# A change to a kernel

A Trainium2 kernel in raw Bass. Each change is traced through the code before it is run; then its result is given, and at the end why.

## The inputs

From the reference program:

~~~python
D_MODEL = 1024
BATCH = 1
SEQ = 256
DEPTH = 2
GRID_W = 64
CTX_LEN = 256
N_MIXERS = 2
N_A = (DEPTH + 1) // 2
N_B = DEPTH // 2
D_MIX = D_MODEL
CHUNK = 128
CM_GROUPS = 8
CM_GROUP_DIM = D_MIX // CM_GROUPS
SSM_GROUP = 16
SSM_GROUPS = D_MIX // SSM_GROUP
SSM_STATE = 64
PEER_HEADS = 8
PEER_KEYS = 128
PEER_EXPERTS = PEER_KEYS * PEER_KEYS
PEER_TOPK = 16
PEER_DKEY = 512
PEER_DHALF = PEER_DKEY // 2
PEER_BLOCK = 128
N_MOD = 6
EPS = 1e-6
CHUNK_2 = 64
QBLOCK = 128
N_A_2 = DEPTH // 2
N_B_2 = DEPTH - N_A_2
FOX_HEADS = 16
FOX_HEAD_DIM = 64
FOX_WIDTH = FOX_HEADS * FOX_HEAD_DIM
MLA_HEADS = 16
MLA_NOPE = 128
MLA_ROPE = 64
MLA_V = 128
KV_LORA = 256
Q_LORA = 768
ROPE_THETA = 10000.0
D_FF = 2816
CONV_W = 3
_drawn_inputs = setup_inputs
def setup_inputs(seed=0):
    out = dict(first_inputs(seed))
    for name, value in second_inputs(seed + 1).items():
        if name != "x":
            out[name + "_2"] = value
    return out
def setup_inputs(seed=0):
    import zlib
    import numpy as np
    out = dict(_drawn_inputs(seed))
    spreads = {}
    factors = {'ctx': 8.0,
     'c_ctx': 8.0,
     'ada_b': 2.832,
     'norm1_g': 7.885,
     'norm2_g': 8.0,
     'final_g': 2.759,
     'cm_ln_g': 8.0,
     'cm_ln_b': 8.0,
     'cm_b_s': 8.0,
     'ssm_lam_re': 8.0,
     'ssm_lam_im': 3.269,
     'ssm_log_step': 4.484,
     'ssm_b_re': 4.671,
     'ssm_b_im': 4.797,
     'ssm_c_re': 4.796,
     'ssm_c_im': 4.724,
     'peer_w_q': 3.276,
     'peer_keys': 3.295,
     'peer_u': 3.658,
     'peer_v': 3.252,
     'fox_norm_2': 8.0,
     'kv_in_norm_2': 8.0,
     'kv_norm_2': 8.0,
     'mla_norm_2': 8.0,
     'q_norm_2': 8.0,
     'ffn_norm_2': 4.926,
     'ffn_conv_b_2': 8.0,
     'final_norm_2': 2.839}
    for name, (base, spread) in spreads.items():
        noise = np.random.default_rng([zlib.crc32(name.encode()), seed]).standard_normal(out[name].shape)
        drawn = base * np.exp(spread * noise) if base else spread * noise
        out[name] = __import__('jax').numpy.asarray(drawn.astype(out[name].dtype))
    for name, factor in factors.items():
        out[name] = (out[name] * factor).astype(out[name].dtype)
    return out
~~~

## The kernel

This version passes the check below. Parts that the changes do not touch are left out, as marked.

~~~python
import math
from contextlib import ExitStack
import numpy as np
import concourse.bass as bass
from concourse import mybir
ALU = mybir.AluOpType
ACT = mybir.ActivationFunctionType
F32 = mybir.dt.float32
U32 = mybir.dt.uint32
F22 = mybir.dt.float32r
HIGH = 0xFFFFF000
AX_X = mybir.AxisListType.X
ds = bass.ds
P = 128
D = 1024
KT = D // P
SEQ = 256
TOK = 2 * SEQ
# ... lines 19 to 21 left out
GRID_W = 64
BLK = 2048
COLS = BLK // KT
SLOTS = 4
HEADS, KEYS, TOPK, DHALF = 8, 128, 16, 256
EXPERTS = KEYS * KEYS
RING = 8
# ... lines 29 to 50 left out
    def __init__(self, sem, credit=0):
        self.sem, self.total, self.credit = sem, credit, credit
# ... lines 53 to 56 left out
class Chain:
    def __init__(self, sem):
        self.sem, self.n, self.it, self.per = sem, 0, None, 0
    def link(self, eng, ins):
        self.n += 1
        ins.then_inc(self.sem, 1)
        eng.wait_ge(self.sem, self.n if self.it is None else self.it * self.per + self.n)
    def enter(self, it, per):
        self.it, self.per, self.start = it, per, self.n
    def leave(self, rounds):
        assert self.n - self.start == self.per, (self.n - self.start, self.per)
        self.n = self.start + self.per * rounds
        self.it = None
# ... lines 70 to 72 left out
def program(nc, t):
    with ExitStack() as ctx:
# ... lines 75 to 86 left out
        HT = sb("HT", [P, KT, TOK])
# ... lines 88 to 90 left out
        with nc.sbuf_tensor("AR", [P, 30208], F32) as whole_arena:
# ... lines 92 to 94 left out
        XP = sb("XP", [P, 2, KT, SEQ], F22)
        GVP = sb("GVP", [P, 2, 2, SEQ], F22)
        PARTS_END = 6144 + 6 * BLK + 2 * KT * SEQ + 4 * SEQ
        PS = ctx.enter_context(nc.psum_tensor("PS", [P, 8, 512], F32))
# ... lines 99 to 107 left out
        def view(off, *dims):
            n = int(np.prod(dims))
            assert off + n <= 30208
            ap = AR[:, off:off + n]
            if len(dims) == 2:
                return ap.rearrange("p (a b) -> p a b", a=dims[0])
            if len(dims) == 3:
                return ap.rearrange("p (a b c) -> p a b c", a=dims[0], b=dims[1])
            if len(dims) == 4:
                return ap.rearrange("p (a b c d) -> p a b c d", a=dims[0], b=dims[1], c=dims[2])
            return ap
# ... lines 119 to 122 left out
        IOTA = CON[:, C_IOTA:C_IOTA + TOPK]
# ... lines 124 to 128 left out
        w_used = [sem(f"w_used{s}") for s in range(SLOTS)]
# ... lines 130 to 143 left out
        pool = Chain(sem("pool_chain"))
# ... lines 145 to 150 left out
        def load(slot, n, src, cols=BLK):
            sp.wait_ge(w_used[slot], n + 1)
# ... lines 153 to 155 left out
        def apart(eng):
            eng.sem_inc(parted, 1)
        def row(ap):
            return ap.partition_broadcast(P)
        def setup():
            in_sem, cs_done = sem("inputs_in"), sem("silu_done")
            CV = SM[:, 24:24 + 2 * KT].rearrange("p (k c) -> p k c", c=2)
            CS = SM[:, 44:44 + 2 * KT].rearrange("p (k c) -> p k c", c=2)
            xr = x_ready.plan(1)
            def sync():
                for one, n in [(one, 1) for one in w_used] + primed_sems:
                    sp.sem_inc(one, n)
                for signal in (sums_taken, u_used, v_used, y_taken, q_saved, s_saved):
# ... lines 169 to 196 left out
        def norm(src, tbs, gain=None, mod=None, dst=None, width=D, junk=None, out_ht=True, ht_off=0, grow=None, keep=False):
# ... lines 198 to 215 left out
            def act_():
# ... lines 217 to 229 left out
                for i, tb in enumerate(tbs):
                    for q in range(halves):
                        m = min(4, kt - 4 * q)
                        a.wait_ge(n_turned.sem, tu + i * halves + q + 1)
                        a.copy(HT[:, 4 * q:4 * q + m, ht_off + i * P:ht_off + (i + 1) * P],
                               PS[:, 4 + (i * halves + q) % 4, 0:m * P].rearrange("p (k t) -> p k t", k=m)).then_inc(n_ht.sem, 1)
            def dve_():
# ... lines 237 to 240 left out
                if mod:
                    for shift, scale in dict.fromkeys(mod):
                        sc = AR[:, scale:scale + D]
                        dve.link(v, v.scalar_tensor_tensor(sc, sc, 1.0, grow, ALU.add, ALU.mult))
                for i, tb in enumerate(tbs):
                    if not keep:
                        v.wait_ge(n_std.sem, sd + i + 1)
                        dve.link(v, v.reciprocal(RSTD[:, i:i + 1], STD[:, i:i + 1]))
                    mul = AR[:, mod[i][1]:mod[i][1] + D] if mod else grow
                    one = v.scalar_tensor_tensor(dst(tb), src(tb), RSTD[:, i:i + 1], mul, ALU.mult, ALU.mult)
                    if mod:
                        dve.link(v, one)
                        one = v.tensor_tensor(dst(tb), dst(tb), AR[:, mod[i][0]:mod[i][0] + D], ALU.add)
                    one.then_inc(n_h.sem, 1)
            def pe_():
                if not out_ht:
                    return
                for i, tb in enumerate(tbs):
                    pe.wait_ge(n_h.sem, hh + i + 1)
                    for q in range(halves):
# ... lines 261 to 263 left out
                        elif ht:
# ... lines 265 to 274 left out
        def turn(src, tbs, kt, ready, ready_at, dst):
# ... lines 276 to 288 left out
            def act_():
                for i, tb in enumerate(tbs):
                    for q in range(halves):
                        b = i * halves + q
                        a.wait_ge(n_turned.sem, tu + b + 1)
                        a.copy(dst(q, i), PS[:, 4 + b % 4, :].rearrange("p (k t) -> p k t", k=4)).then_inc(n_ht.sem, 1)
            return pe_, act_, ht + n * halves
        def linear(w, nblk, ntb, lhs, evac, unroll=4, ht_at=None, kt=KT):
            uw = take([nblk // unroll if s < unroll else 0 for s in range(SLOTS)])
            st = sums_taken.plan(nblk * ntb)
# ... lines 299 to 306 left out
            def pe_():
# ... lines 308 to 310 left out
                with pe.Fori(0, rounds) as r:
                    for s in range(unroll):
                        pe.wait_ge(w_full[s], (r + uw[s] + 1) * 16)
                        pe.wait_ge(sums_taken.sem, r * (unroll * ntb) + (st + (s - 1) * ntb))
                        for tb in range(ntb):
# ... lines 316 to 318 left out
                        mm.then_inc(w_used[s], 1)
            def take_round(eng, r):
                for s in range(unroll):
                    eng.wait_ge(w_used[s], r + uw[s] + 2)
                    for tb in range(ntb):
                        evac(r * unroll + s, tb, bank(s, tb)).then_inc(sums_taken.sem, 1)
            def take_sums(eng, chain=None, per=0, only=None):
# ... lines 326 to 328 left out
                with eng.Fori(0, rounds) as r:
                    if chain:
                        chain.enter(r, per)
                    take_round(eng, r)
                if chain:
                    chain.leave(rounds)
            return sync, pe_, take_sums, st + nblk * ntb
        def add_gated(gate_of, ntb, tmp, cols=COLS):
            def evac(blk, tb, sums):
# ... lines 338 to 341 left out
                dve.link(v, v.tensor_tensor(half, sums, AR[:, ds(blk * cols + gate_of(tb), cols)], ALU.mult))
# ... lines 343 to 351 left out
        def chunk_mixer(ht_at):
            Z = view(12288, 4, 2 * D)
            WS = view(20480, KT, P)
            BS = view(21504, KT)
# ... lines 356 to 369 left out
            turn_pe, turn_act, turn_end = turn(lambda tb: Z[:, tb, D:2 * D], range(4), KT, mixed, lambda i: 8 * (i + 1),
# ... lines 371 to 399 left out
            def dve_():
# ... lines 401 to 408 left out
                for tb in range(4):
                    zv = Z[:, tb, 0:D]
                    v.wait_ge(std_done, tb + 1)
                    dve.link(v, v.reciprocal(RV[:, tb:tb + 1], STDV[:, tb:tb + 1]))
                    dve.link(v, v.tensor_scalar(zv, zv, NMEAN[:, tb:tb + 1], RV[:, tb:tb + 1], ALU.add, ALU.mult))
                    dve.link(v, v.tensor_tensor(zv, zv, LNG, ALU.mult))
                    v.tensor_tensor(zv, zv, LNB, ALU.add).then_inc(v_done, 1)
                v.wait_ge(sums_taken.sem, in_end)
                for tb in range(4):
                    v.wait_ge(mix_done, tb + 1)
                    for h in range(KT):
# ... lines 420 to 424 left out
            def pe_():
                in_pe()
                pe.wait_ge(par_in, li + 64)
                for tb in range(4):
# ... lines 429 to 431 left out
                    for h in range(KT):
# ... lines 433 to 439 left out
        u_full = [sem(f"u_full{s}") for s in range(RING)]
        v_full = [sem(f"v_full{s}") for s in range(RING)]
        u_used, v_used = Signal(sem("u_used"), RING), Signal(sem("v_used"), RING)
        keys_in, q_saved = Signal(sem("keys_in")), Signal(sem("q_saved"), 2)
        q_sums = Signal(sem("q_sums"))
        s_sums, s_saved = Signal(sem("s_sums")), Signal(sem("s_saved"), 2)
        ids_ready, top_shift, exp_done = Signal(sem("ids_ready")), Signal(sem("top_shift")), Signal(sem("exp_done"))
# ... lines 447 to 449 left out
        def peer(layer, ntb, ht_at):
            T = ntb * P
            UB = view(12288, RING, D)
            VB = [view(i * D, D) for i in range(4)] + [view((6 + i) * D, D) for i in range(4)]
            KEY = view(20480, HEADS, 4, KEYS)
            QT = view(24576, 4, TOK)
# ... lines 456 to 458 left out
            OH = view(28416, 2, TOPK, TOPK)
            DIAG = view(4 * D, 4, P)
            YG = view(10 * D, D)
            at = 64
            TV, IXF, TAB, K12 = (SM[:, at + 32 * i:at + 32 * (i + 1)].rearrange("p (h k) -> p h k", h=2) for i in range(4))
            TI = SM[:, 192:224].bitcast(U32).rearrange("p (h k) -> p h k", h=2)
            TABU = SM[:, 224:256].bitcast(U32).rearrange("p (h k) -> p h k", h=2)
            TS, EX = view(28928, 4, TOPK), view(28992, 4, TOPK)
            TC = SM[:, 272:288].bitcast(U32)
            NTOP, SUM = view(29056, 4), view(29060, 4)
            RSUM = SM[:, 306:307]
            EX2 = view(4 * D + 640, TOPK)
            ACTV = SM[:, 308:372].rearrange("p (t k) -> p t k", t=4)
            GELU = SM[:, 372:436].rearrange("p (t k) -> p t k", t=4)
# ... lines 473 to 479 stand in the diff
            rb = ring_use[0]
            ring_use[0] += HEADS * per_slot
            uw = take([HEADS, HEADS, 0, 0])
            uu, vu = u_used.plan(rows_n), v_used.plan(rows_n)
            ki = keys_in.plan(16)
            q_first, qs_first = q_sums.plan(HEADS * 2 + 4), q_saved.plan(HEADS * 4 + 4)
            qm, qs = q_first + 4, qs_first + 4
            HALF = T // 2
            sm_, sv = s_sums.plan(n), s_saved.plan(n)
            ir, tsh, ed = ids_ready.plan(n), top_shift.plan(n), exp_done.plan(n)
            gd, wr, dr = gelu_done.plan(n), w_ready.plan(n), diag_ready.plan(rows_n)
            yt = y_taken.plan(n)
            hh = n_h.total
            st = sums_taken.total
            xr = x_ready.plan(1)
            H_ROWS = ntb * TOPK
            def sync():
                sp.wait_ge(n_h.sem, hh)
                sp.dma_start(KEY, t["peer_keys"][layer].rearrange("p h a b k -> p h (a b) k")).then_inc(keys_in.sem, 16)
# ... lines 499 to 504 stand in the diff
                        pe.wait_ge(w_full[j // 2], (h + uw[j // 2] + 1) * 16)
                    pe.wait_ge(q_saved.sem, h * 4 + (qs + j - 1))
# ... lines 507 to 515 stand in the diff
                        if part == 0 and j % 2 == 0:
                            pe.wait_ge(w_full[j // 2], (uw[j // 2] + 1) * 16)
                        pe.wait_ge(q_saved.sem, qs_first + part * 4 + j - 1)
                        for k in range(KT):
                            mm = pe.matmul(PS[:, j % 2, 0:HALF], W[:, j // 2, k * COLS + (j % 2) * P:k * COLS + (j % 2 + 1) * P],
                                           HT[:, k, part * HALF:(part + 1) * HALF], start=(k == 0), stop=(k == KT - 1))
                        mm.then_inc(w_used[j // 2] if part and j % 2 else q_sums.sem, 1)
                    pe.wait_ge(q_saved.sem, qs_first + part * 4 + 4)
                    key_scores(0, range(part * ntb // 2, (part + 1) * ntb // 2))
            def key_scores(h, tbs):
                for tb in tbs:
                    pe.wait_ge(s_saved.sem, h * ntb + (sv + tb - 1))
                    for half in range(2):
                        for c in range(2):
                            mm = pe.matmul(PS[:, 2 + tb % 2, half * KEYS:(half + 1) * KEYS],
                                           QT[:, half * 2 + c, tb * P:(tb + 1) * P],
# ... lines 532 to 540 stand in the diff
                        i = tb * TOPK + k
                        pe.wait_ge(diag_ready.sem, h * H_ROWS + (dr + i + 1))
                        pe.wait_ge(v_full[i % RING], (h * per_slot + (rb + i // RING + 1)) * 16)
                        for c in range(2):
# ... lines 545 to 566 stand in the diff
                        if part and j % 2:
                            a.wait_ge(w_used[j // 2], uw[j // 2] + 2)
                        else:
                            a.wait_ge(q_sums.sem, q_first + (4 + j // 2 if part else j) + 1)
                        a.copy(QT[:, j, part * HALF:(part + 1) * HALF], PS[:, j % 2, 0:HALF]).then_inc(q_saved.sem, 1)
                    save_scores(0, range(part * ntb // 2, (part + 1) * ntb // 2))
# ... lines 573 to 603 stand in the diff
                for j in range(m):
                    last = v.max(vals[j][:, 0:8], src[j])
                dve.link(v, last)
                apart(v)
                for j in range(m):
                    v.max_index(ix[j][:, 0:8], vals[j][:, 0:8], src[j])
                    last = v.match_replace(scratch[j], vals[j][:, 0:8], src[j], NEG)
                dve.link(v, last)
                apart(v)
                for j in range(m):
                    last = v.max(vals[j][:, 8:16], scratch[j])
                dve.link(v, last)
                apart(v)
                for j in range(m):
                    last = v.max_index(ix[j][:, 8:16], vals[j][:, 8:16], scratch[j])
                dve.link(v, last)
            def choose(h, tb):
                v.wait_ge(s_saved.sem, h * ntb + (sv + tb + 1))
# ... lines 622 to 624 left out
                dve.link(v, v.tensor_tensor(CAND.rearrange("p (a b) -> p a b", a=TOPK),
                                            TV[:, 0, :].unsqueeze(2).to_broadcast([P, TOPK, TOPK]),
                                            TV[:, 1, :].unsqueeze(1).to_broadcast([P, TOPK, TOPK]), ALU.add))
# ... lines 628 to 630 left out
                dve.link(v, v.tensor_scalar(TABU[:, 1, :], TC, 15, None, ALU.bitwise_and))
                dve.link(v, v.tensor_copy(TAB, TABU))
                flat = OH.rearrange("p h k j -> p (h k) j")
                dve.link(v, v.tensor_tensor(flat, TAB.rearrange("p h k -> p (h k)").unsqueeze(2).to_broadcast([P, 2 * TOPK, TOPK]),
                                            IOTA.unsqueeze(1).to_broadcast([P, 2 * TOPK, TOPK]), ALU.is_equal))
                dve.link(v, v.tensor_tensor(OH, OH, IXF.unsqueeze(2).to_broadcast([P, 2, TOPK, TOPK]), ALU.mult))
                dve.link(v, v.tensor_reduce(K12.rearrange("p h k -> p (h k)"), flat, AX_X, ALU.add))
                dve.link(v, v.scalar_tensor_tensor(EX2, K12[:, 0, :], float(KEYS), K12[:, 1, :], ALU.mult, ALU.add))
                v.tensor_scalar(IDS[:, tb, :], EX2, float(layer * EXPERTS), None, ALU.add).then_inc(ids_ready.sem, 1)
            def gates(h, tb):
                v.wait_ge(exp_done.sem, h * ntb + (ed + tb + 1))
                dve.link(v, v.reciprocal(RSUM, SUM[:, tb:tb + 1]))
                dve.link(v, v.tensor_scalar(GATE[:, tb, :], EX[:, tb, :], RSUM, None, ALU.mult))
            def add_rows(m):
                h, tb = m
                v.wait_ge(v_used.sem, h * H_ROWS + (vu + (tb + 1) * TOPK))
                gate = MODX[5] if tb < 2 else MODC[5]
                sums = PS[:, 4 + (tb % 2) * 2:6 + (tb % 2) * 2, :].rearrange("p a b -> p (a b)")
                dve.link(v, v.tensor_tensor(YG, sums, gate, ALU.mult))
                v.tensor_tensor(XA[:, tb, :], XA[:, tb, :], YG, ALU.add).then_inc(y_taken.sem, 1)
            def dve_head(h, more, before=True):
                for tb in range(ntb):
                    for k in range(TOPK):
                        i = tb * TOPK + k
                        v.wait_ge(u_full[i % RING], (h * per_slot + (rb + i // RING + 1)) * 16)
                        v.tensor_tensor_reduce(UB[:, i % RING, :], UB[:, i % RING, :], H[:, tb, :], 1.0, 0.0,
                                               ALU.mult, ALU.add, ACTV[:, tb, k:k + 1]).then_inc(u_used.sem, 1)
                    if tb:
                        add_rows((h, tb - 1))
                    elif before:
                        add_rows((h - 1, ntb - 1))
                        gates(h, ntb - 1)
                    v.wait_ge(gelu_done.sem, h * ntb + (gd + tb + 1))
                    v.tensor_tensor(WGT[:, tb, :], GELU[:, tb, :], GATE[:, tb, :], ALU.mult).then_inc(w_ready.sem, 1)
                    if more:
                        if tb:
                            gates(h + 1, tb - 1)
                        choose(h + 1, tb)
            LINKS = 15
            def dve_():
                v.wait_ge(n_h.sem, hh)
                for tb in range(ntb):
                    choose(0, tb)
                    gates(0, tb)
                dve_head(0, True, before=False)
                with v.Fori(1, HEADS - 1) as h:
                    dve.enter(h - 1, ntb * (LINKS + 2 + 1))
                    dve_head(h, True)
                    dve.leave(HEADS - 2)
                dve_head(HEADS - 1, False)
# ... lines 681 to 709 stand in the diff
        A8S = SM[:, 192:320].rearrange("p (r g) -> p r g", r=2)
        mats_stored = Signal(sem("mats_stored"))
        def front(cs_done, CS, load_x):
            at = [N_MOD * DEPTH * D]
            def new(*dims):
                ap = view(at[0], *dims)
                at[0] += int(np.prod(dims))
                return ap
            small = [0]
            HF = HT[:, :, :].rearrange("p k t -> p (k t)")
            def tiny(*dims):
                n = int(np.prod(dims))
                ap = HF[:, small[0]:small[0] + n]
                small[0] += n
                return ap.rearrange("p (a b) -> p a b", a=dims[0]) if len(dims) == 2 else ap.rearrange("p (a b c) -> p a b c", a=dims[0], b=dims[1])
            G_ = GROUPS
            LR, LI, LOGS, STEP, E, MAG, TH, K, RED, SN, CS_, A_R, A_I, DEN, X1, X2, CO_R, CO_I = (tiny(1, G_) for _ in range(18))
            BR, BI, CR, CI, BBR, BBI = (new(G_, GDIM) for _ in range(6))
            T1, T2 = new(G_, GDIM), new(G_, GDIM)
            PR, PI = new(T8 + 1, G_), new(T8 + 1, G_)
            INR, INI, OUTR, OUTI = (new(T8, G_) for _ in range(4))
# ... lines 731 to 796 left out
            def act_():
# ... lines 798 to 805 left out
                with a.Fori(0, NCH) as c:
                    a.wait_ge(ev_added, 1 + c)
                    for j in range(PER):
                        s, n = slot_use(c, j)
                        a.wait_ge(w_used[s], n + 2)
                        a.copy(EV[:, j * COLS:(j + 1) * COLS], PS[0:2, 6 + j % 2, 0:COLS]).then_inc(ev_saved, 1)
                    a.wait_ge(mt_sums, 1 + c + 1)
                    a.wait_ge(mt_out, 1 + c * 16)
                    a.copy(MT.rearrange("p (b g) x -> p b (g x)", b=4), PS[:, 0:4, :]).then_inc(mt_saved, 1)
                    a.wait_ge(k_sums, 1 + c + 1)
                    a.wait_ge(k_out, 1 + c * N_K)
                    a.copy(KS, PS[:, 4, 0:2 * P].rearrange("p (g d x) -> p g d x", g=CG, d=2)).then_inc(k_saved, 1)
# ... lines 818 to 826 left out
            def dve_():
                L = lambda ins: dve.link(v, ins)
# ... lines 829 to 900 left out
                with v.Fori(0, NCH) as c:
                    dve.enter(c, 9)
# ... lines 903 to 924 left out
                    dve.leave(NCH)
            def pe_():
                pe.wait_ge(cs_done, 1)
                with pe.Fori(0, NCH) as c:
                    for j in range(PER):
# ... lines 930 to 932 left out
                        for k in range(KT):
                            mm = pe.matmul(PS[0:2, 6 + j % 2, 0:COLS], CS[:, k, :], W[:, s, k * COLS:(k + 1) * COLS],
                                           start=(k == 0), stop=(k == KT - 1))
                        mm.then_inc(w_used[s], 1)
# ... lines 937 to 950 left out
        def ssm(ht_at):
# ... lines 952 to 984 left out
            def to_h(blk, tb, sums):
                return a.copy(H[:, tb, ds(blk * COLS, COLS)], sums)
            in_sync, in_pe, in_take, in_end = linear(t["ssm_w_in"], 4, 4, lambda k, tb: HT[:, k, tb * P:(tb + 1) * P], to_h, ht_at=ht_at)
            turn_pe, turn_act, turn_end = turn(lambda tb: VAL[:, tb, :], range(2), KT, z_done, lambda i: i + 1,
# ... lines 989 to 994 left out
            def lag_rows(eng, c, u, d, dst, full):
                for s in range(T8):
                    at = d * LAGS + s * GDIM
                    eng.dma_start(dst[u][s * GDIM:(s + 1) * GDIM], lag_scr[:, ds(c * CG, CG), at:at + P]).then_inc(full[u], 16)
            def pool_():
                g.wait_ge(v_sums, 2 + NCH)
                with g.Fori(0, ROUNDS) as r:
                    for u in range(2):
                        g.wait_ge(y_sums, r * 2 + (1 + u))
                        apart(g)
# ... lines 1005 to 1043 left out
            def pe_():
                in_pe()
                def turn_inputs(c, u):
                    pe.wait_ge(uc_cut, c + 1)
                    pe.wait_ge(ut_saved, 1 + c)
                    apart(pe)
# ... lines 1050 to 1062 left out
                def state_round(r, more):
                    for u in range(2):
                        states(r * 2 + u, r, u)
                        if more or u == 0:
# ... lines 1067 to 1087 left out
                with pe.Fori(0, NW // 4) as r:
                    for s in range(4):
                        pe.wait_ge(w_full[s], (r + uw[s] + 1) * 16)
                        pe.wait_ge(sums_taken.sem, r * 8 + (st + (s // 2 - 1) * 4))
                        for tb in range(2):
                            for k in range(KT):
                                mm = pe.matmul(PS[:, s, tb * COLS:(tb + 1) * COLS], HT[:, k, tb * P:(tb + 1) * P],
                                               W[:, s, k * COLS:(k + 1) * COLS], start=(k == 0), stop=(k == KT - 1))
                        mm.then_inc(w_used[s], 1)
            def act_():
                in_take(a)
                def cut_inputs(c, r, u):
                    a.wait_ge(uc_in[u], r * 16 + 16)
                    a.wait_ge(ut_sums, 1 + c)
                    a.copy(UCG[u].rearrange("k g (s c) -> k g s c", s=T8), UC[u].rearrange("k s (g c) -> k g s c", g=CG)).then_inc(uc_cut, 1)
                def save_round(r, more):
                    for u in range(2):
# ... lines 1105 to 1108 left out
                        a.copy(UTST[u], PS[:, 4 + 3 * u, :].rearrange("p (g k) -> p g k", g=CG)).then_inc(ut_saved, 1)
                        if u == 0:
                            cut_inputs(c + 1, r, 1)
                        elif more:
                            cut_inputs(c + 1, r + 1, 0)
                        a.wait_ge(v_sums, 2 + c + 1)
                        for x in range(2):
                            ins = a.copy(V[0:64, :, x, ds(c * CG, CG)].rearrange("p k g -> p g k"), parts(u)[0:64, :, x, :])
# ... lines 1117 to 1122 left out
                with a.Fori(1, NBLK - 1) as j:
                    for h in range(2):
                        a.wait_ge(whole[h], j + 1)
                    a.copy(V[:, ds(j, 1)].rearrange("p a r g -> p (a r) g"), STATE_).then_inc(placed, 1)
                a.wait_ge(placed, NBLK - 1)
                def cut_states(c, u):
                    a.wait_ge(y_sums, 1 + c)
                    a.copy(UTLS[u], UTL[:, ds(c * CG, CG), :]).then_inc(hst_done, 1)
# ... lines 1131 to 1133 left out
                    a.copy(HST[u][0:64], fwd).then_inc(hst_done, 1)
                    a.copy(HST[u][64:P][:, :, :, ::-1], bwd).then_inc(hst_done, 1)
                def save_y(c, r, u):
                    a.wait_ge(y_sums, 2 + c + 1)
                    a.wait_ge(y_out[u], 1 + r * 16)
                    a.copy(YC[u].rearrange("k t (g x) -> k g t x", g=CG)[:, :, ::-1, :],
# ... lines 1140 to 1152 left out
                with a.Fori(0, NW // 4) as r:
                    for s in (1, 3):
                        a.wait_ge(w_used[s], r + uw[s] + 2)
                        a.wait_ge(sums_taken.sem, r * 8 + (st + (s // 2) * 4))
                        a.activation(SG, PS[:, s, :].rearrange("p (t c) -> p t c", t=2), ACT.Sigmoid).then_inc(sg_done, 1)
            def dve_():
# ... lines 1159 to 1198 left out
                for tb in range(2):
                    dve.link(v, v.tensor_tensor(H[:, tb, :], H[:, tb, :], DROW, ALU.mult))
                    v.tensor_tensor(Y[:, tb, :], Y[:, tb, :], H[:, tb, :], ALU.add).then_inc(y_done, 1)
                with v.Fori(0, NW // 4) as r:
                    dve.enter(r, 8)
                    for s in (1, 3):
                        v.wait_ge(sg_done, r * 2 + (s // 2 + 1))
                        v.wait_ge(w_used[s - 1], r + uw[s - 1] + 2)
                        for tb in range(2):
# ... lines 1208 to 1210 left out
                            dve.link(v, v.tensor_tensor(x, PS[:, s - 1, tb * COLS:(tb + 1) * COLS], SG[:, tb, :], ALU.mult))
                            dve.link(v, v.tensor_tensor(x, x, AR[:, ds(col + 2 * D, COLS)], ALU.mult))
                            v.tensor_tensor(dst, dst, x, ALU.add).then_inc(sums_taken.sem, 2)
                    dve.leave(NW // 4)
# ... lines 1215 to 1221 left out
        def fox(ht_at):
# ... lines 1223 to 1229 left out
            FW = view(8192, KT, FOX_H)
# ... lines 1231 to 1241 left out
            turn_pe, turn_act, turn_end = turn(lambda tb: O[:, tb, :], range(2), KT, o_taken, lambda i: 1 + 4 * PAIRS,
# ... lines 1243 to 1258 left out
            def pe_():
                def project(r, s):
# ... lines 1261 to 1263 left out
                    for part in range(2):
                        for k in range(KT):
                            mm = pe.matmul(PS[:, s, part * SEQ:(part + 1) * SEQ], W[:, s, k * COLS + part * P:k * COLS + (part + 1) * P],
                                           HT[:, k, 0:SEQ], start=(k == 0), stop=(k == KT - 1))
                    mm.then_inc(w_used[s], 1)
                    if s == 0:
                        pe.wait_ge(w_full[2], (r + uw[2] + 1) * 16)
                        pe.wait_ge(v_saved, r)
                        for tb in range(2):
                            for k in range(KT):
                                mm = pe.matmul(PS[:, 2, tb * COLS:(tb + 1) * COLS], HT[:, k, tb * P:(tb + 1) * P],
                                               W[:, 2, k * COLS:(k + 1) * COLS], start=(k == 0), stop=(k == KT - 1))
                        mm.then_inc(w_used[2], 1)
                def scores(r, s):
# ... lines 1278 to 1307 left out
                def pe_round(r, more):
                    for s in range(2):
                        scores(r, s)
                        if s == 0:
                            project(r, 1)
                        elif more:
# ... lines 1314 to 1318 left out
                for tb in range(2):
                    for k in range(KT):
                        mm = pe.matmul(PS[:, 7, tb * FOX_H:(tb + 1) * FOX_H], HT[:, k, tb * P:(tb + 1) * P], FW[:, k, :],
                                       start=(k == 0), stop=(k == KT - 1))
# ... lines 1323 to 1329 left out
            def act_():
                def save(r, s):
                    a.wait_ge(w_used[s], r + uw[s] + 2)
                    a.activation(QP[:, s, :], PS[:, s, 0:SEQ], ACT.Copy, scale=FOX_D ** -0.5).then_inc(qk_saved, 1)
                    a.copy(KP[:, s, :], PS[:, s, SEQ:2 * SEQ]).then_inc(qk_saved, 1)
                    if s == 0:
                        a.wait_ge(w_used[2], r + uw[2] + 2)
                        a.copy(VT[:, :, ds(r * COLS, COLS)], PS[:, 2, :].rearrange("p (t c) -> p t c", t=2)).then_inc(v_saved, 1)
# ... lines 1338 to 1346 left out
                def save_turned(r, s):
                    j = r * 2 + s
                    for i in range(2):
                        a.wait_ge(pt_sums, 1 + j * 2 + (i + 1))
                        a.copy(PTB[:, i, :], PS[:, 5 + i, 0:SCORES]).then_inc(pt_saved, 1)
                def act_round(r, more):
                    for s in range(2):
# ... lines 1354 to 1356 left out
                        elif more:
# ... lines 1358 to 1368 left out
            def dve_():
# ... lines 1370 to 1375 left out
                def pair(j, more):
# ... lines 1377 to 1435 left out
        def ffn(layer, ht_at):
# ... lines 1437 to 1455 left out
            def sync():
                sp.wait_ge(x_ready.sem, xr)
                sp.dma_start(CW, t["ffn_conv"][layer]).then_inc(cw_in, 16)
                def fetch(s, c, first=False):
                    if first:
                        load(s, uw[s], t[names[s]][c])
                    else:
                        sp.wait_ge(split_done, split_at(s, c - 1))
                        sp.dma_start(W[:, s, :], wblock(t[names[s]], c)).then_inc(w_full[s], 16)
# ... lines 1465 to 1478 left out
            def pe_():
                def project(c):
                    for s in range(2):
# ... lines 1482 to 1488 left out
                        mm.then_inc(w_used[s], 1)
                def output(c, start, stop):
# ... lines 1491 to 1499 left out
                    mm.then_inc(w_used[2], 1)
# ... lines 1501 to 1509 left out
            def act_():
                def save_high(s, c):
                    a.wait_ge(masked, split_at(s, c))
                    a.copy(WP[:, s, 0, :], WT).then_inc(high_done, 1)
                def chunk(c, more):
                    a.wait_ge(cw_ready, c0 + c + 1)
                    a.wait_ge(conv_done, 1 + c0 + c)
                    for s in range(2):
                        a.wait_ge(w_used[s], c + uw[s] + 2)
                        for m in range(2):
                            i = s * 2 + m
                            src = PS[:, 4 + s, m * SEQ:(m + 1) * SEQ]
                            a.copy(U[:, i, 2:SEQ + 2], src).then_inc(u_saved, 1)
# ... lines 1523 to 1537 left out
            def dve_():
# ... lines 1539 to 1543 left out
                def split_block(s, c):
                    v.wait_ge(w_full[s], (c + uw[s] + 1) * 16)
                    v.wait_ge(w_used[s], c + (uw[s] + 1))
# ... lines 1547 to 1578 left out
                v.wait_ge(w_used[2], uw[2] + FFC + 1)
# ... lines 1580 to 1589 left out
        def rope(dst, src, t1, t2, done):
# ... lines 1591 to 1596 left out
            return v.tensor_tensor(dst[:, 1, :], t1[:, 1, :], t2[:, 1, :], ALU.add).then_inc(done, 1)
        def mla_down(ht_at):
# ... lines 1599 to 1607 left out
            def pe_():
                pe.wait_ge(n_ht.sem, ht_at)
                pe.wait_ge(sums_taken.sem, st)
                for b in range(n_blk):
# ... lines 1612 to 1621 left out
                    mm.then_inc(w_used[s], 1)
            def act_():
                for b in range(n_blk):
                    s = b % SLOTS
                    a.wait_ge(w_used[s], uw[s] + b // SLOTS + 2)
                    sums = PS[:, b, :].rearrange("p (t c) -> p t c", t=2)
                    dst = H[:, 0:2, b * COLS:(b + 1) * COLS] if b < n_blk - 2 else H[:, 2:4, 0:KVL] if b == n_blk - 2 else RAW
                    a.copy(dst, sums).then_inc(saved, 1)
# ... lines 1630 to 1634 left out
        def mla(ht_at):
# ... lines 1636 to 1663 left out
            def pe_():
                def project(r):
                    for u in range(UNITS):
# ... lines 1667 to 1671 left out
                        if u < 3:
# ... lines 1673 to 1676 left out
                            mm.then_inc(w_used[s], 1)
# ... lines 1678 to 1684 left out
                        else:
# ... lines 1686 to 1689 left out
                            mm.then_inc(p_sums if tb == 0 else w_used[s], 1)
                def scores(r):
# ... lines 1692 to 1726 left out
            def act_():
                def save(r):
                    for u in range(UNITS):
                        if u < 3:
                            a.wait_ge(w_used[u], r + (uw[u] + 2))
                        elif u < 6:
                            a.wait_ge(p_sums, r * 3 + (u - 2))
                        else:
                            a.wait_ge(w_used[3], r + (uw[3] + 2))
# ... lines 1736 to 1755 left out
                def save_turned(r):
                    for i in range(G4):
                        a.wait_ge(pt_sums, BY_HEAD + 1 + r * G4 + (i + 1))
                        a.copy(PTB[:, i, :], PS[:, i, 0:SCORES]).then_inc(pt_saved, 1)
# ... lines 1760 to 1854 left out
        def _(eng):
# ... lines 1856 to 1859 left out
        def _(eng):
# ... lines 1861 to 1864 left out
        def _(eng):
# ... lines 1866 to 1869 left out
        def _(eng):
# ... lines 1871 to 1874 left out
        def _(eng):
# ... lines 1876 to 1885 left out
def constants():
    rows = np.repeat(np.arange(SEQ // GRID_W, dtype=np.float32), GRID_W)
# ... lines 1888 to 1964 left out
~~~

## The check

Each version is built for the chip and then run in the instruction-level simulator with its race detector on. The run must end, and the outputs must be finite and agree with the reference within bounds. A version can fail by a data race, a semaphore race, a deadlock, NaN or inf, wrong values, a read of memory that it has not written, or a refusal by the build. The simulator fills memory that was never written with NaN and refuses most reads of bytes that still belong to an earlier tile.

## Change 1, to the kernel above

~~~diff
--- before.py
+++ after.py
@@ -473,7 +473,7 @@
             GATE = SM[:, 436:500].rearrange("p (t k) -> p t k", t=4)
             WGT = GELU
             IDS = view(4 * D + 512, 4, TOPK).bitcast(U32)
-            IDP = view(4 * D + 576, 4, TOPK).bitcast(U32)
+            IDP = view(4 * D + 704, 2, 4, TOPK).bitcast(U32)
             n = HEADS * ntb
             rows_n = n * TOPK
             per_slot = ntb * TOPK // RING
@@ -499,6 +499,11 @@
                 with sp.Fori(0, HEADS) as h:
                     for s in range(2):
                         load(s, h + uw[s], wblock(t[f"peer_w_q{layer}"], h * 2 + s))
+            SPREAD = H_ROWS - 8
+            def projected(rows):
+                return min(4 * KT, -(-rows * 4 * KT // SPREAD))
+            def saved_at(j):
+                return next(i for i in range(H_ROWS) if projected(i + 1) >= (j + 1) * KT) + 5
             def queries(h):
                 for j in range(4):
                     if j % 2 == 0:
@@ -507,9 +512,9 @@
                     for k in range(KT):
                         mm = pe.matmul(PS[:, j % 2, 0:T], W[:, j // 2, k * COLS + (j % 2) * P:k * COLS + (j % 2 + 1) * P],
                                        HT[:, k, 0:T], start=(k == 0), stop=(k == KT - 1))
-                    mm.then_inc(w_used[j // 2] if j % 2 else q_sums.sem, 1)
-                pe.wait_ge(q_saved.sem, h * 4 + (qs + 4))
-                key_scores(h, range(ntb))
+                        if k == KT - 1:
+                            mm.then_inc(w_used[j // 2] if j % 2 else q_sums.sem, 1)
+                        yield
             def first_queries():
                 for part in range(2):
                     for j in range(4):
@@ -532,9 +537,12 @@
                                            KEY[:, ds(h, 1), half * 2 + c, :].rearrange("p a k -> p (a k)"),
                                            start=(c == 0), stop=(c == 1))
                     mm.then_inc(s_sums.sem, 1)
-            def pe_head(h, more):
-                if more:
-                    queries(h + 1)
+            def pe_head(h, scores, ahead):
+                if scores:
+                    pe.wait_ge(q_saved.sem, (h + 1) * 4 + (qs + 4))
+                    key_scores(h + 1, range(ntb))
+                left = queries(h + 2) if ahead else iter(())
+                done = 0
                 for tb in range(ntb):
                     pe.wait_ge(y_taken.sem, h * ntb + (yt + tb - 1))
                     for k in range(TOPK):
@@ -545,22 +553,27 @@
                             mm = pe.matmul(PS[:, 4 + (tb % 2) * 2 + c, :], DIAG[:, k % 4, :], VB[i % RING][:, c * 512:(c + 1) * 512],
                                            start=(k == 0), stop=(k == TOPK - 1))
                         mm.then_inc(v_used.sem, 1)
+                        while done < projected(i + 1):
+                            next(left, None)
+                            done += 1
+                next(left, None)
             def pe_():
                 pe.wait_ge(n_ht.sem, ht_at)
                 pe.wait_ge(sums_taken.sem, st)
                 pe.wait_ge(keys_in.sem, ki + 16)
                 first_queries()
-                with pe.Fori(0, HEADS - 1) as h:
-                    pe_head(h, True)
-                pe_head(HEADS - 1, False)
-            def save_queries(h):
-                for j in range(4):
-                    if j % 2:
-                        a.wait_ge(w_used[j // 2], h + (uw[j // 2] + 2))
-                    else:
-                        a.wait_ge(q_sums.sem, h * 2 + (qm + j // 2 + 1))
-                    a.copy(QT[:, j, 0:T], PS[:, j % 2, 0:T]).then_inc(q_saved.sem, 1)
-                save_scores(h, range(ntb))
+                for _ in queries(1):
+                    pass
+                with pe.Fori(0, HEADS - 2) as h:
+                    pe_head(h, True, True)
+                pe_head(HEADS - 2, True, False)
+                pe_head(HEADS - 1, False, False)
+            def save_query(h, j):
+                if j % 2:
+                    a.wait_ge(w_used[j // 2], h + (uw[j // 2] + 2))
+                else:
+                    a.wait_ge(q_sums.sem, h * 2 + (qm + j // 2 + 1))
+                a.copy(QT[:, j, 0:T], PS[:, j % 2, 0:T]).then_inc(q_saved.sem, 1)
             def save_first_queries():
                 for part in range(2):
                     for j in range(4):
@@ -573,31 +586,37 @@
             def save_scores(h, tbs):
                 for tb in tbs:
                     a.wait_ge(s_sums.sem, h * ntb + (sm_ + tb + 1))
-                    a.wait_ge(ids_ready.sem, h * ntb + (ir + tb + 1 - ntb) if not isinstance(h, int) else ir)
+                    a.wait_ge(ids_ready.sem, ir if isinstance(h, int) and h == 0 else h * ntb + (ir + tb + 1 - ntb))
                     a.copy(S[:, tb], PS[:, 2 + tb % 2, 0:2 * KEYS].rearrange("p (h k) -> p h k", h=2)).then_inc(s_saved.sem, 1)
             def exps(h, tb):
                 a.wait_ge(top_shift.sem, h * ntb + (tsh + tb + 1))
                 a.activation(EX[:, tb, :], TS[:, tb, :], ACT.Exp, bias=NTOP[:, tb:tb + 1], accum_out=SUM[:, tb:tb + 1]).then_inc(exp_done.sem, 1)
-            def act_head(h, more):
-                if more:
-                    save_queries(h + 1)
+            def act_head(h, scores, ahead):
+                if scores:
+                    save_scores(h + 1, range(ntb))
                 for tb in range(ntb):
                     a.wait_ge(u_used.sem, h * H_ROWS + (uu + (tb + 1) * TOPK))
                     a.activation(GELU[:, tb, :], ACTV[:, tb, :], ACT.Gelu_apprx_tanh).then_inc(gelu_done.sem, 1)
                     a.wait_ge(w_ready.sem, h * ntb + (wr + tb + 1))
                     for k in range(TOPK):
+                        for j in range(4):
+                            if ahead and saved_at(j) == tb * TOPK + k:
+                                save_query(h + 2, j)
                         a.wait_ge(v_used.sem, h * H_ROWS + (vu + tb * TOPK + k - 3))
                         a.mul(DIAG[:, k % 4, :], IDENT, WGT[:, tb, k:k + 1]).then_inc(diag_ready.sem, 1)
-                    if more:
+                    if scores:
                         exps(h + 1, tb)
             def act_():
                 a.wait_ge(n_h.sem, hh)
                 save_first_queries()
+                for j in range(4):
+                    save_query(1, j)
                 for tb in range(ntb):
                     exps(0, tb)
-                with a.Fori(0, HEADS - 1) as h:
-                    act_head(h, True)
-                act_head(HEADS - 1, False)
+                with a.Fori(0, HEADS - 2) as h:
+                    act_head(h, True, True)
+                act_head(HEADS - 2, True, False)
+                act_head(HEADS - 1, False, False)
             def best16(vals, ix, src, scratch):
                 m = len(src)
                 apart(v)
@@ -681,29 +700,40 @@
                 add_rows((HEADS - 1, ntb - 1))
                 v.wait_ge(y_taken.sem, yt + n)
                 v.memset(SM[:, 500:501], 0.0).then_inc(x_ready.sem, 1)
-            def pool_head(h):
-                def fetch(tb, k, table, ring, full, used):
-                    i = tb * TOPK + k
-                    g.wait_ge(used[0].sem, h * H_ROWS + (used[1] + i + 1 - RING))
-                    apart(g)
-                    g.indirect_dma_start(out=ring[i % RING], out_offset=None, in_=table,
-                                         in_offset=bass.IndirectOffsetOnAxis(ap=IDP[:, tb, k:k + 1], axis=0)).then_inc(full[i % RING], 16)
-                ub = [UB[:, i, :] for i in range(RING)]
-                for tb in range(ntb + 1):
-                    if tb < ntb:
-                        g.wait_ge(ids_ready.sem, h * ntb + (ir + tb + 1))
-                        apart(g)
-                        pool.link(g, g.tensor_copy(IDP[:, tb, :], IDS[:, tb, :]))
+            ub = [UB[:, i, :] for i in range(RING)]
+            def fetch(h, odd, i, table, ring, full, used):
+                tb, k = divmod(i, TOPK)
+                g.wait_ge(used[0].sem, h * H_ROWS + (used[1] + i + 1 - RING))
+                apart(g)
+                g.indirect_dma_start(out=ring[i % RING], out_offset=None, in_=table,
+                                     in_offset=bass.IndirectOffsetOnAxis(ap=IDP[:, odd, tb, k:k + 1], axis=0)).then_inc(full[i % RING], 16)
+            def take_ids(h, odd, tb):
+                g.wait_ge(ids_ready.sem, h * ntb + (ir + tb + 1))
+                apart(g)
+                pool.link(g, g.tensor_copy(IDP[:, odd, tb, :], IDS[:, tb, :]))
+            def fetch_u(h, odd, i):
+                fetch(h, odd, i, t["peer_u"], ub, u_full, (u_used, uu))
+            def fetch_v(h, odd, i):
+                fetch(h, odd, i, t["peer_v"], VB, v_full, (v_used, vu))
+            def pool_head(h, odd, before=True):
+                for tb in range(ntb):
+                    take_ids(h, odd, tb)
                     for k in range(TOPK):
-                        if tb < ntb:
-                            fetch(tb, k, t["peer_u"], ub, u_full, (u_used, uu))
+                        fetch_u(h, odd, tb * TOPK + k)
                         if tb:
-                            fetch(tb - 1, k, t["peer_v"], VB, v_full, (v_used, vu))
+                            fetch_v(h, odd, (tb - 1) * TOPK + k)
+                        elif before:
+                            fetch_v(h - 1, 1 - odd, (ntb - 1) * TOPK + k)
             def pool_():
-                with g.Fori(0, HEADS) as h:
-                    pool.enter(h, ntb)
-                    pool_head(h)
-                    pool.leave(HEADS)
+                pool_head(0, 0, before=False)
+                with g.Fori(0, HEADS // 2 - 1) as r:
+                    pool.enter(r, 2 * ntb)
+                    pool_head(r * 2 + 1, 1)
+                    pool_head(r * 2 + 2, 0)
+                    pool.leave(HEADS // 2 - 1)
+                pool_head(HEADS - 1, 1)
+                for k in range(TOPK):
+                    fetch_v(HEADS - 1, 1, (ntb - 1) * TOPK + k)
             return Stage(sync=sync, pe=pe_, act=act_, dve=dve_, pool=pool_)
         NCH = GROUPS // CG
         A8R = SM[:, 64:192].rearrange("p (r g) -> p r g", r=2)
~~~

### Trace

1. The diff, in order.
 - `IDP` moves from `view(4 * D + 576, 4, TOPK)` to `view(4 * D + 704, 2, 4, TOPK)`, two halves.
 - `projected` and `saved_at` are Python schedules. `queries` becomes a generator of 32 matmuls (banks 0 and 1, `w_full`, `q_saved`, `q_sums`, `w_used`).
 - `pe_head` does key scores for h+1 (banks 2, 3), then mixes the queries of h+2 into the value rows (banks 4 to 7).
 - `pe_` adds `queries(1)` in front, loops HEADS-2 times and peels two heads.
 - ACT: `save_query` is placed by row, the `ids_ready` condition changes, and the loop is peeled the same way.
 - Pool: the last tile's V gathers of h-1 move into tile 0 of head h; the loop covers two heads.

2. Space of `IDP`. It covers columns 4096+704 = 4800 to 4928. `DIAG` is 4096 to 4608, `IDS` 4608 to 4672, `EX2` 4736 to 4752. `VB` is 0 to 4096 and 6144 to 10240; `YG` starts at 10240. `MODX[5]` is defined in left-out lines; the layout leaves 5120 to 6144 for it, above 4928. Each half is written by `take_ids(h, odd, tb)` before `fetch_u` and `fetch_v` read it under the same `odd`. No overlap appears among the printed views.

3. Is a half overwritten while a gather still reads its indices? Head h rewrites the half of h-2 after `g.wait_ge(ids_ready.sem, h * ntb + (ir + tb + 1))`. For tb=0 that increment comes from `choose(h, 0)` inside `dve_head(h - 1)`, which stands after `add_rows((h - 2, ntb - 1))`. That waits `v_used` for every row of h-2, and PE increments `v_used` only after `v_full`, the full count of 16 per gather. U gathers of h-2 were consumed by DVE through `u_full` earlier still. For h=2, `dve_head(1, True)` has `before` true, so the chain exists on the first reuse. Within one call of `peer`, heads 0 and 1 use fresh halves. Order holds, and the Trainium skill agrees that the full 16 means the DMA landed.

4. Parity. `pool_head(0, 0)`, then r=0: heads 1 (odd 1) and 2 (odd 0); r=1: 3 and 4; r=2: 5 and 6; then head 7 with odd 1. The carried V of h-1 uses `1 - odd`: head 1 takes half 0, head 7 takes half 0 of head 6. The final loop fetches V of 7 from half 1. Total V rows are complete, in the old order. Chain: with ntb=4, four links before, then `enter(r, 8)`, eight links per trip, `leave(3)`; n goes 4 to 28 and head 7 adds 4 (32, all heads). The count agrees.

5. Can the delayed V gathers deadlock DVE? In `dve_head(h)` tile 0, all 16 U rows are consumed before `add_rows((h-1, ntb-1))`. Pool at k issues U row k, needing `u_used` of row k-8 only, then V row (ntb-1)*16+k, needing `v_used` eight rows back. PE reaches those rows once ACT builds `DIAG`, after `w_ready(h-1, ntb-1)`, which DVE gave before entering head h. `take_ids(h, 0)` needs `choose(h, 0)`, done in tile 0 of `dve_head(h-1)`. No cycle.

6. The generator's pace. For ntb=4: H_ROWS=64, SPREAD=56, `projected(rows)` = ceil(rows*32/56), 1 at row 0 and 32 at row 55. Queries j end at rows 12, 26, 40, 54, so `saved_at` gives 17, 31, 45, 59, all below 64. For ntb=2: SPREAD=24, ends at rows 5, 11, 17, 23, saves at 10, 16, 22, 28, below 32. All four saves are emitted once per head. The last `next(left, None)` just ends the generator.

7. Can ACT and PE block each other? ACT at row 17 waits for query 0, which PE issues after row 12; the diagonals through row 16 precede that wait. PE starts query 2 at row 28 and needs `q_saved` at (h+2)*4+qs+1, the save of query 0 at ACT row 17. Query 3 starts at row 42 and needs the save at 31. Query 0 starts at row 0 and needs three saves of h+1, made in the previous head, or for head 0 by the `save_query(1, j)` before the loop. For ntb=2, query 2 starts when 17 steps are due: row 12, needing ACT row 10; query 3 at row 18 needs ACT row 16. `DIAG` row i needs only `v_used` through row i-4. Nothing circular.

8. `QT` reuse. `save_query(h+2, j)` overwrites `QT[:, j]` that `key_scores(h+1)` reads. It waits on `w_used` or `q_sums` of matmuls issued after all key scores of h+1, and the skill's TensorE page says matmuls complete in program order. Key scores of h+1 wait `(h + 1) * 4 + (qs + 4)`, exactly the fourth save of h+1; for head 0, `queries(1)` and the four `save_query(1, j)` supply it. `save_first_queries` makes eight saves, ending at qs+4, so the base matches.

9. PSUM. Interleaved groups use different banks: queries 0/1, values 4 to 7, so one `start` does not clear another's bits (skill, PSUM page). Bank j%2 is rewritten only after its earlier save: j=1 waits h*4+qs, the last save of the head before. Query 0 of T=512 columns fills one bank exactly.

10. Scores. `save_scores(h+1)` waits `ids_ready` at (h+1)*ntb+ir+tb+1-ntb, which is `choose(h, tb)`: DVE has finished S there. The new test matters for integer h=7 and h=1 to 7; integer 0 still gives `ir`. Those choices ran in `dve_head(h-1)`, the last of them at least as far as its `top_shift` before ACT enters head h, because `exps(h, ntb-1)` needed the last `top_shift`. `key_scores(h+1)` therefore gets its banks back.

11. Weights and totals. ACT heads 0 to 5 save queries 2 to 7; PE does the same; `w_used` rises once per slot per head as `sync` expects. `W` is reloaded only after the slot's last matmul has counted. `HT` stays unwritten until a later stage after `x_ready`. The dropped `q_saved` wait after the old `queries` reappears at the top of `pe_head`. Operands keep their engines and dtypes.

12. Weighing. The riskiest access is Pool's overwrite of an `IDP` half beside gathers of two heads back; the line `v.wait_ge(v_used.sem, h * H_ROWS + (vu + (tb + 1) * TOPK))`, reached before `choose`, closes it. The mixed PE and ACT waits also resolve with rows to spare. The remaining doubt is left-out layout lines. The forecast is a pass.

Verdict before the run: it passes the check (chance of passing: 88 in 100).

### Result

The version passed the check. It also gave the right result on a Trainium2 chip.

## Why change 1 passed

A near version failed with a data race:

~~~text
RaceCondition: Single-core race (core 0)
WRITE(AR) without proper synchronization with prior op READ(AR) that updates v_full0 to 1056, but this WRITE only waited on v_full0 >= 1040.
Prior Instruction I-13973 :  PL DMACopy out=[dt.float32@AR_set:[[30208, 128], [1, 1024]]] in=[dt.float32@in_peer_v_set:[[1024, 32768], [1, 1024]], dt.uint32@AR_set+4680:[[30208, 128], [1, 1]], R[Pool_last_index_13971]] queue=qPoolDynamic mode=Copy oob_is_err=True cce_op=AluOpType.bypass single_packet=False ant_dge_precooked=False  update:S[v_full0]+=16
[cut]
~~~

From that version to this one:

~~~diff
--- before.py
+++ after.py
@@ -474,5 +474,5 @@
             WGT = GELU
             IDS = view(4 * D + 512, 4, TOPK).bitcast(U32)
-            IDP = view(4 * D + 576, 4, TOPK).bitcast(U32)
+            IDP = view(4 * D + 704, 2, 4, TOPK).bitcast(U32)
             n = HEADS * ntb
             rows_n = n * TOPK
@@ -702,36 +702,37 @@
                 v.memset(SM[:, 500:501], 0.0).then_inc(x_ready.sem, 1)
             ub = [UB[:, i, :] for i in range(RING)]
-            def fetch(h, i, table, ring, full, used):
+            def fetch(h, odd, i, table, ring, full, used):
                 tb, k = divmod(i, TOPK)
                 g.wait_ge(used[0].sem, h * H_ROWS + (used[1] + i + 1 - RING))
                 apart(g)
                 g.indirect_dma_start(out=ring[i % RING], out_offset=None, in_=table,
-                                     in_offset=bass.IndirectOffsetOnAxis(ap=IDP[:, tb, k:k + 1], axis=0)).then_inc(full[i % RING], 16)
-            def take_ids(h, tb):
+                                     in_offset=bass.IndirectOffsetOnAxis(ap=IDP[:, odd, tb, k:k + 1], axis=0)).then_inc(full[i % RING], 16)
+            def take_ids(h, odd, tb):
                 g.wait_ge(ids_ready.sem, h * ntb + (ir + tb + 1))
                 apart(g)
-                pool.link(g, g.tensor_copy(IDP[:, tb, :], IDS[:, tb, :]))
-            def fetch_u(h, i):
-                fetch(h, i, t["peer_u"], ub, u_full, (u_used, uu))
-            def fetch_v(h, i):
-                fetch(h, i, t["peer_v"], VB, v_full, (v_used, vu))
-            def pool_block(h, tb, before):
-                take_ids(h, tb)
+                pool.link(g, g.tensor_copy(IDP[:, odd, tb, :], IDS[:, tb, :]))
+            def fetch_u(h, odd, i):
+                fetch(h, odd, i, t["peer_u"], ub, u_full, (u_used, uu))
+            def fetch_v(h, odd, i):
+                fetch(h, odd, i, t["peer_v"], VB, v_full, (v_used, vu))
+            def pool_head(h, odd, before=True):
+                for tb in range(ntb):
+                    take_ids(h, odd, tb)
+                    for k in range(TOPK):
+                        fetch_u(h, odd, tb * TOPK + k)
+                        if tb:
+                            fetch_v(h, odd, (tb - 1) * TOPK + k)
+                        elif before:
+                            fetch_v(h - 1, 1 - odd, (ntb - 1) * TOPK + k)
+            def pool_():
+                pool_head(0, 0, before=False)
+                with g.Fori(0, HEADS // 2 - 1) as r:
+                    pool.enter(r, 2 * ntb)
+                    pool_head(r * 2 + 1, 1)
+                    pool_head(r * 2 + 2, 0)
+                    pool.leave(HEADS // 2 - 1)
+                pool_head(HEADS - 1, 1)
                 for k in range(TOPK):
-                    fetch_u(h, tb * TOPK + k)
-                    if tb:
-                        fetch_v(h, (tb - 1) * TOPK + k)
-                    elif before:
-                        fetch_v(h - 1, (ntb - 1) * TOPK + k)
-            def pool_():
-                for tb in range(ntb):
-                    pool_block(0, tb, False)
-                with g.Fori(1, HEADS) as h:
-                    pool.enter(h - 1, ntb)
-                    for tb in range(ntb):
-                        pool_block(h, tb, True)
-                    pool.leave(HEADS - 1)
-                for k in range(TOPK):
-                    fetch_v(HEADS - 1, (ntb - 1) * TOPK + k)
+                    fetch_v(HEADS - 1, 1, (ntb - 1) * TOPK + k)
             return Stage(sync=sync, pe=pe_, act=act_, dve=dve_, pool=pool_)
         NCH = GROUPS // CG
~~~

The easiest place to break is Pool's `tensor_copy` into `IDP` while a V gather may still be reading its indices there. With two halves, `take_ids(h, odd, 0)` overwrites head h-2. It waits for `choose(h, 0)`, which follows `add_rows((h - 2, ntb - 1))` in `dve_head(h - 1)`. That call waits for every `v_used` of h-2, and PE raises `v_used` only after the gather's `v_full`.

The near version had one `IDP`, at 4672. The message's gather reads 4680: tile 0, index 8, which uses ring slot 0. 1056 is that slot's 66th completion and 1040 its 65th. Likely this is head 0 of a peer with `ntb` 2, after one of 64 completions per slot, and the write is `take_ids(1, 0)`; the message does not name it. V row 15 needs `v_used` only through row 7, so row 8 was unproven. `choose(1, 0)` waits for no V row of head 0. The added `odd` index sends head 1's ids to the other half.

The rule, from the message and the skill's DMA page: an index buffer is free once the gather's full increment has been waited for.

The trace in hindsight. The forecast was right. Step 3 decided it: it found the `IDP` reuse and the `add_rows` wait that closes it.

Step 7 is false in "needs only `v_used` through row i-4": each tile's diagonals also wait for `w_ready`. Step 10 is false in "integer h=7 and h=1 to 7": the integer calls are 0 and 7 only; 1 to 6 come from the loop register. Its "Those choices ran in `dve_head(h-1)`" does not hold for head 0, whose choices run at the start of `dve_`.

The row numbers in step 6 (12, 26, 40, 54 and 5, 11, 17, 23) and the link count of 32 in step 4 recount correctly; `projected` already reaches 32 at row 54, one row before the row 55 that step 6 names.

Step 2's place for `MODX[5]` and step 11's claim about `HT` rested on left-out lines. The pass shows that neither caused a fault in this run, nor did the layout; it does not show where `MODX[5]` lies.

To carry over. When gathers of one head are moved into the next, check that whoever overwrites their index buffer has waited, directly or through consumers, for every gather's full completion. Test the smallest tile count, where ring waits prove least.
